# A change to a kernel

A Trainium2 kernel in raw Bass. Each change is traced through the code before it is run; then its result is given, and at the end why.

## The inputs

From the reference program:

~~~python
D_MODEL = 1024
BATCH = 1
SEQ = 1024
DEPTH = 2
GRID_W = 64
CTX_LEN = 256
N_MIXERS = 2
D_INNER = D_MODEL
HEAD_DIM = 64
N_HEADS = D_INNER // HEAD_DIM
N_FGROUPS = 8
FGROUP_DIM = D_INNER // N_FGROUPS
LORA_DECAY = 64
LORA_ICLR = 64
LORA_VRES = 32
N_DIR = 2
N_TSHIFT = 6
N_FOURIER = (DEPTH + 1) // 2
N_RWKV = DEPTH // 2
RMS_EPS = 1e-6
GN_EPS = 64e-5
kernel_name = "fnet_rwkv7_sandwich_adaln_prefix_trunk"
_drawn_inputs = setup_inputs
def setup_inputs(seed: int = 0) -> dict:
    key = jax.random.key(seed)
    ks = iter(jax.random.split(key, 40))
    nrm = lambda shape, s: jax.random.normal(next(ks), shape, jnp.float32) * s
    nv = max(N_RWKV - 1, 0)
    return {
        "x": nrm((BATCH, SEQ, D_MODEL), 1.0),
        "c": nrm((BATCH, D_MODEL), 1.0),
        "ctx": nrm((BATCH, CTX_LEN, D_MODEL), 1.0),
        "c_ctx": nrm((D_MODEL,), 1.0),
        "mod_w": nrm((DEPTH, D_MODEL, 3 * D_MODEL), D_MODEL ** -0.5),
        "mod_b": nrm((DEPTH, 3 * D_MODEL), 0.02),
        "norm_pre": 1.0 + nrm((DEPTH, D_MODEL), 0.05),
        "norm_post": 1.0 + nrm((DEPTH, D_MODEL), 0.05),
        "f_w_in": nrm((N_FOURIER, D_MODEL, 2 * D_INNER), D_MODEL ** -0.5),
        "f_w_mix": nrm((N_FOURIER, N_FGROUPS, FGROUP_DIM, FGROUP_DIM), FGROUP_DIM ** -0.5),
        "f_b_mix": nrm((N_FOURIER, D_INNER), 0.02),
        "f_w_out": nrm((N_FOURIER, D_INNER, D_MODEL), D_INNER ** -0.5),
        "r_mu": jax.random.uniform(next(ks), (N_RWKV, N_TSHIFT, D_MODEL), jnp.float32),
        "r_w_in": nrm((N_RWKV, 4, D_MODEL, D_INNER), D_MODEL ** -0.5),
        "r_w0": jax.random.uniform(next(ks), (N_RWKV, N_DIR, D_INNER), jnp.float32, minval=-3.0, maxval=0.5),
        "r_w1": nrm((N_RWKV, N_DIR, D_MODEL, LORA_DECAY), D_MODEL ** -0.5),
        "r_w2": nrm((N_RWKV, N_DIR, LORA_DECAY, D_INNER), 0.5 * LORA_DECAY ** -0.5),
        "r_a0": nrm((N_RWKV, N_DIR, D_INNER), 0.5),
        "r_a1": nrm((N_RWKV, N_DIR, D_MODEL, LORA_ICLR), D_MODEL ** -0.5),
        "r_a2": nrm((N_RWKV, N_DIR, LORA_ICLR, D_INNER), LORA_ICLR ** -0.5),
        "r_v0": nrm((nv, D_INNER), 0.5),
        "r_v1": nrm((nv, D_MODEL, LORA_VRES), D_MODEL ** -0.5),
        "r_v2": nrm((nv, LORA_VRES, D_INNER), LORA_VRES ** -0.5),
        "r_k_k": 1.0 + nrm((N_RWKV, D_INNER), 0.1),
        "r_k_a": 1.0 + nrm((N_RWKV, D_INNER), 0.1),
        "r_r_k": nrm((N_RWKV, N_HEADS, HEAD_DIM), 0.1),
        "r_ln_w": 1.0 + nrm((N_RWKV, D_INNER), 0.05),
        "r_ln_b": nrm((N_RWKV, D_INNER), 0.01),
        "r_w_out": nrm((N_RWKV, D_INNER, D_MODEL), D_INNER ** -0.5),
    }
def setup_inputs(seed=0):
    import zlib
    import numpy as np
    out = dict(_drawn_inputs(seed))
    spreads = {}
    factors = {'f_b_mix': 3.676, 'r_ln_w': 2.852, 'r_ln_b': 40.768}
    for name, (base, spread) in spreads.items():
        noise = np.random.default_rng([zlib.crc32(name.encode()), seed]).standard_normal(out[name].shape)
        drawn = base * np.exp(spread * noise) if base else spread * noise
        out[name] = __import__('jax').numpy.asarray(drawn.astype(out[name].dtype))
    for name, factor in factors.items():
        out[name] = (out[name] * factor).astype(out[name].dtype)
    return out
~~~

## The kernel

This version passes the check below. Parts that the changes do not touch are left out, as marked.

~~~python
from contextlib import ExitStack
import numpy as np
import concourse.bass as bass
from concourse import mybir
F32 = mybir.dt.float32
I32 = mybir.dt.int32
AX = mybir.AxisListType.X
ALU = mybir.AluOpType
ACT = mybir.ActivationFunctionType
P = 128
D = 1024
KT = D // P
CTX = 256
LAT = 1024
T = CTX + LAT
HD = 64
LORA = 64
NDIR = 2
CH = 128
NCH = T // CH
FG = P
HALF = LAT // 2
# ... lines 23 to 37 left out
def build(nc, A):
    es = ExitStack()
    with es:
# ... lines 41 to 66 left out
        ones = es.enter_context(nc.sbuf_tensor("ones", [P, P], F32))
# ... lines 68 to 108 left out
        with ExitStack() as ph:
            def sb(name, shape):
                return ph.enter_context(nc.sbuf_tensor(name, shape, F32))
# ... lines 112 to 118 left out
            to = sb("time_tab_odd", [P, 2, 2, QUART])
# ... lines 120 to 133 left out
            BZ, BX, BY, BCU, BCZ = 0, 1, 2, 7, 5
# ... lines 135 to 148 left out
            ab = work[:, 0:T].rearrange("p (c e) -> p c e", c=NCH)
# ... lines 150 to 161 left out
            with nc.Block() as block:
                @block.sync
                def _(sp):
# ... lines 165 to 182 left out
                    sp.dma_start(to[:], A["todd"]).then_inc(tl_in, 16)
# ... lines 184 to 201 left out
                def _(g):
# ... lines 203 to 211 left out
                    g.memset(hones[0:HD, 0:HD], 1.0).then_inc(cst, 1)
                    g.wait_ge(cst, 7)
                    g.memset(hones[HD:P, HD:P], 1.0).then_inc(cst, 1)
# ... lines 215 to 229 left out
                def _(act):
# ... lines 231 to 241 left out
                    for g in range(KT):
                        act.wait_ge(cwp, g + 1)
                        act.activation(cw[:, g, :], ps[:, 6 - g % 2 * 4, 0:256], ACT.Copy).then_inc(cwr, 1)
# ... lines 245 to 249 left out
                    def keep(g, name, i, bank):
                        act.wait_ge(p_mm, part_done(g, i))
                        act.activation(part[name][:], ps[:, bank, :], ACT.Copy).then_inc(p_kept, 1)
                    for g in range(KT):
# ... lines 254 to 268 left out
                        act.activation(ub[:, 0:CTX], ps[:, BCU, 0:CTX], ACT.Copy).then_inc(u_out, 1)
# ... lines 270 to 272 left out
                        act.activation(ab[:, 8:10, :], ps[:, 0, 0:2 * P].rearrange("p (c e) -> p c e", c=2), ACT.Copy).then_inc(abx_out, 1)
                        act.activation(am[:], ps[0:1, 0, 2 * P:4 * P], ACT.Copy).then_inc(abx_out, 1)
# ... lines 275 to 277 left out
                        act.activation(qs[:, 0:QUART + 1], ps[:, 6, 0:QUART + 1], ACT.Copy).then_inc(q_out, 1)
                        act.wait_ge(f_mm, g * 5 + 2)
                        act.activation(qs[:, QUART + 1:2 * QUART + 1], ps[:, 7, 0:QUART], ACT.Copy).then_inc(q_out, 1)
                @block.vector
                def _(v):
# ... lines 283 to 324 left out
                    def add(g, last, bank, name, out):
                        v.wait_ge(p_mm, part_done(g, last))
                        v.wait_ge(p_kept, g * 3 + KEPT[name])
                        v.tensor_tensor(out, ps[:, bank, :], part[name][:], ALU.add).then_inc(p_sum, 1)
# ... lines 329 to 331 left out
                    for g in range(KT):
                        lo, hi = ub[:, U0:U0 + HALF], ub[:, U0 + HALF + 1:T + 2][:, ::-1]
# ... lines 334 to 340 left out
                        v.tensor_tensor(ue[:, 0:HALF], lo, hi, ALU.add).then_inc(fold1, 1)
                        v.tensor_copy(ue[:, HALF:HALF + 1], ub[:, U0 + HALF:U0 + HALF + 1]).then_inc(fold1, 1)
                        v.tensor_tensor(uo[:, 1:HALF], lo[:, 1:], hi[:, 1:], ALU.subtract).then_inc(fold1, 1)
                        v.tensor_tensor(uo[:, 0:1], lo[:, QUART:QUART + 1], hi[:, QUART:QUART + 1], ALU.subtract).then_inc(fold1, 1)
# ... lines 345 to 352 left out
                        for q in range(2):
                            v.wait_ge(ab_mm, g * 3 + q + 1)
                            v.tensor_copy(ab[:, 4 * q:4 * q + 4, :], ps[:, 6 + q, :].rearrange("p (c e) -> p c e", c=4)).then_inc(ab_out, 1)
# ... lines 356 to 382 left out
                def _(pe):
# ... lines 384 to 436 left out
                    def product(g, i):
                        bank = {1: BX, 6: BX, 7: BX, 4: BX, 5: BY, 3: BY, 2: BZ}[i]
# ... lines 439 to 453 left out
                        for k in range(4):
# ... lines 455 to 457 left out
                            mm = pe.matmul(ps[:, bank, :], w[:, k, :], x[:, k, :], start=k == 0 and i in (1, 5, 2), stop=k == 3, skip_group_check=True)
                        mm.then_inc(p_mm, 1)
                    pe.wait_ge(cwr, KT)
                    for g in range(KT):
# ... lines 462 to 481 left out
                        time_parts(7, 6, to[:, :, 1, :])
                        time_parts(3, 0, te[:, :, 0, :], True)
                        time_parts(4, 2, to[:, :, 0, :])
# ... lines 485 to 489 left out
                        for c in range(2):
                            pe.matmul(ps[:, 5, 0:CTX], ab[:, 8 + c, :], tc[:, c, :], start=c == 0, stop=False)
# ... lines 492 to 498 left out
        with ExitStack() as ph:
            def sb(name, shape):
                return ph.enter_context(nc.sbuf_tensor(name, shape, F32))
# ... lines 502 to 517 left out
            cols = lambda t: slice(t * P, t * P + P)
            def shift_ctx(v, done, i):
# ... lines 520 to 523 left out
                lo, hi = max(a, 1), min(b, CTX - 1)
                v.tensor_tensor(nbc[:, :, lo:hi], h[:, :, lo - 1:hi - 1], h[:, :, lo + 1:hi + 1], ALU.add).then_inc(done, 1)
                end = 0 if i == 0 else CTX - 1
                from_ = 1 if i == 0 else CTX - 2
                v.tensor_copy(nbc[:, :, end:end + 1], h[:, :, from_:from_ + 1]).then_inc(done, 1)
# ... lines 529 to 533 left out
            with nc.Block() as block:
# ... lines 535 to 606 left out
                def _(act):
# ... lines 608 to 628 left out
                    for c in range(2):
                        for b in range(2):
                            act.activation(postb[:, c, b * 512:b * 512 + 512], ps[:, 4 + 2 * c + b, :], ACT.Copy).then_inc(pb_out, 1)
# ... lines 632 to 734 left out
        with ExitStack() as ph:
            def sb(name, shape):
                return ph.enter_context(nc.sbuf_tensor(name, shape, F32))
            def chunks(t):
                return t.rearrange("p (c t) -> p c t", t=CH)
            w, w2 = sb("w_slab", [P, 2, KT, P]), sb("lora_up", [P, 2, P])
# ... lines 741 to 743 left out
            sa = [unit(3 + 2 * u, 2).rearrange("p (d t) -> p d t", d=NDIR) for u in range(2)]
            ksum = fo[:, 2, 1, 0:LAT]
            sw, vo = [fo[:, 0], fo[:, 1]], sa
# ... lines 747 to 749 left out
            quarter = lambda t, lo, b: t[:, lo:lo + 4, CTX + 512 * b:CTX + 512 * b + 512]
# ... lines 751 to 771 left out
            BX, BY, BZ = (0, 5), (1, 6), (2, 7)
# ... lines 773 to 788 left out
            pair = lambda t: t.rearrange("p (b t) -> p b t", b=2)
            half = lambda h: slice(h * HD, (h + 1) * HD)
# ... lines 791 to 793 left out
            with nc.Block() as block:
                @block.sync
                def _(sp):
                    def load_w(i):
                        sp.dma_start(w[:, i % 2], A["rwin"][i]).then_inc(w_in[i % 2], 16)
                    def load_w2(e):
                        if e >= 2:
                            sp.wait_ge(up_mm, 3 * (e - 1))
                        sp.dma_start(w2[:, e % 2], A["w2a2"][e % KT, :, 1 - e // KT]).then_inc(w2_in[e % 2], 16)
# ... lines 803 to 906 left out
                def _(pe):
                    def block_of(i, bank, b, a, n, src, done, mix0=None):
                        for k in range(KT):
                            if mix0 is not None:
                                pe.wait_ge(mixed, mix0 + b * KT + k + 1)
                            mm = pe.matmul(ps[:, bank, 0:n], (w1t if i is None else w[:, i % 2])[:, k, :], src[:, k, a:a + n], start=k == 0, stop=k == KT - 1)
                        mm.then_inc(done, 1)
                    def up(e, b):
# ... lines 915 to 923 left out
                        for d in range(NDIR):
                            r = slice(d * LORA, (d + 1) * LORA)
                            mm = pe.matmul(ps[:, 6 + d, 0:n], w2[r, e % 2, :], (hida if e < UPW else hidw)[r, a:a + n], start=True, stop=True)
# ... lines 927 to 936 left out
                    def token_major(j):
# ... lines 938 to 942 left out
                        for t, (bank, a) in enumerate(TILES):
                            mm = pe.transpose(ps[:, bank, a:a + P], v_ch(j)[:, t * P:t * P + P], ident[:])
# ... lines 945 to 984 left out
                    def product(q, i):
                        u = q % 2
                        bank = {1: BX, 6: BX, 7: BX, 4: BX, 5: BY, 3: BY, 2: BZ}[i][u]
# ... lines 988 to 1013 left out
                        for k in range(4):
                            if q == 0 and i in (1, 2):
                                pe.wait_ge(mixed, MIX["r"] + 4 * (i - 1) + k + 1)
                            mm = pe.matmul(ps[:, bank, :], weights(k), x[:, k, :], start=k == 0 and i in (1, 5, 2), stop=k == 3, skip_group_check=True)
# ... lines 1018 to 1028 left out
                def _(act):
                    def up_sigmoid(e, b):
# ... lines 1031 to 1041 left out
                        for d in range(NDIR):
                            act.activation((sw, sa)[m][j % 2][:, d, a:a + n], ps[:, 6 + d, 0:n], ACT.Sigmoid,
# ... lines 1044 to 1048 left out
                    def k_block(j, b):
# ... lines 1050 to 1054 left out
                        act.activation(kn[j % 2][:, a:a + n], ps[:, b, 0:n], ACT.Copy).then_inc(k_out, 1)
# ... lines 1056 to 1058 left out
                    def factor(j):
# ... lines 1060 to 1062 left out
                        for d in range(NDIR):
                            act.activation(fo[:, 0, d], sa[j % 2][:, d], ACT.Identity, scale=vcol("k_a", j), bias=kam[:, j:j + 1]).then_inc(am_ready, 1)
# ... lines 1065 to 1069 left out
                    for b, (a, n) in enumerate(BLK):
                        act.wait_ge(ha_mm, b + 1)
                        act.activation(hida[:, a:a + n], ps[:, 3 + b, 0:n], ACT.Copy).then_inc(ha_out, 1)
# ... lines 1073 to 1079 left out
                    for j in range(KT):
                        for b, (a, n) in enumerate(BLK):
# ... lines 1082 to 1093 left out
                            act.activation(v_ch(j)[:, a:a + n], ps[:, b, 0:n], ACT.Copy).then_inc(v_out, 1)
                    def keep(q, name):
# ... lines 1096 to 1105 left out
                        act.activation(part[name], ps[:, (BY if name == "p5" else BX)[q % 2], :], ACT.Copy).then_inc(p_kept, 1)
                    def r_copy(q):
# ... lines 1108 to 1115 left out
                        act.activation(ro[q % 2][1][:, 0:512], ps[:, BX[q % 2], :], ACT.Copy).then_inc(r_out, 1)
# ... lines 1117 to 1165 left out
                def _(v):
# ... lines 1167 to 1174 left out
                    def k_tile(j):
                        n = [0]
                        def count(ins):
                            n[0] += 1
                            ins.then_inc(kk_steps, 1)
                        k_ = kn[j % 2]
                        banks = ((ps[:, 3:5, :], pair(k_[:, 0:1024]), pair(fo[:, 2, 0, 0:1024])),
# ... lines 1182 to 1195 left out
                        for d in range(NDIR):
                            count(v.scalar_tensor_tensor(fo[:, 1, d], fo[:, 2, 0], -1.0, sa[j % 2][:, d], ALU.mult, ALU.mult))
# ... lines 1198 to 1218 left out
                    def add(q, o):
                        u = q % 2
                        last, bank, name = {"11": (2, BZ, "p1"), "12": (3, BY, "u2"), "22": (7, BX, "p5")}[o]
# ... lines 1222 to 1232 left out
                        v.tensor_tensor(out, ps[:, bank[u], :], part[name], ALU.add).then_inc(p_sum, 1)
# ... lines 1234 to 1238 left out
                    def mix_gate(lo, b, i):
                        v.wait_ge(p_mm, part_done(NPAIR - 1, i))
                        cols = slice(CTX + 512 * b, CTX + 512 * b + 512)
                        for k in range(lo, lo + 4):
# ... lines 1243 to 1319 left out
        NL, NH = LAT // P, KT * 2
# ... lines 1321 to 1326 left out
        every = lambda a: a.unsqueeze(2).broadcast_to([P, NH, HD])
        def load_tile(sp, n, y_in, b_in, g_in):
            tok = slice(ORDER[n] * P, ORDER[n] * P + P)
# ... lines 1330 to 1336 left out
        def centre(v, n):
            return v.scalar_tensor_tensor(heads(y[n % 2][:]), every(sm[n % 2][:]), -1.0 / HD, heads(y[n % 2][:]), ALU.mult, ALU.add)
# ... lines 1339 to 1342 left out
        def deviation(act, n):
            return act.activation(sv[n % 2][:], sv[n % 2][:], ACT.Sqrt, scale=1.0 / HD, bias=eps[:, 1:2])
# ... lines 1345 to 1351 left out
        with ExitStack() as ph:
            def sb(name, shape):
                return ph.enter_context(nc.sbuf_tensor(name, shape, F32))
            two = range(2)
            gl, t1 = ([sb(f"{n}{r}", [P] + s) for r in two] for n, s in (("gated", [KT, P]), ("last_scaled_out", [D])))
            x1 = sb("x1", [P, NL, D])
            pd, pb = sb("last_post_diag", [P, KT, P]), sb("last_post_rows", [P, D])
# ... lines 1359 to 1367 left out
            with nc.Block() as block:
                @block.sync
                def _(sp):
                    sp.dma_start(x1[:], x1_d.rearrange("n p d -> p n d")).then_inc(x_in, 16)
# ... lines 1372 to 1376 left out
                    for n, t in enumerate(ORDER):
                        sp.wait_ge(res, n + 1)
                        sp.dma_start(A["out"][t], x1[:, t]).then_inc(st, 16)
# ... lines 1380 to 1412 left out
                def _(act):
# ... lines 1414 to 1436 left out
                    for b in range(2):
                        act.activation(pb[:, b * 512:b * 512 + 512], ps[:, 2 + b, :], ACT.Copy).then_inc(pb_out, 1)
# ... lines 1439 to 1446 left out
                def _(g):
                    post_diag(g, 1, 0, pd[:], pd_ready)
                    for n, t in enumerate(ORDER):
# ... lines 1450 to 1452 left out
                        g.tensor_tensor(x1[:, t], t1[n % 2][:], x1[:, t], ALU.add).then_inc(res, 1)
                @block.vector
                def _(v):
# ... lines 1456 to 1471 left out
                    def gate(n):
                        r = n % 2
                        for i in two:
                            half = slice(i * 4, i * 4 + 4)
# ... lines 1476 to 1483 left out
                    def out(n):
# ... lines 1485 to 1489 left out
                        v.scalar_tensor_tensor(t1[n % 2][:], oband(n), rs[:, n:n + 1], pb[:], ALU.mult, ALU.mult).then_inc(o_used, 1)
# ... lines 1491 to 1498 left out
                        if n + 2 < NL:
                            means(n + 2)
                            norm(n + 2)
CK = 64
LEVELS = (2, 4, 8, 16, 32)
NMASK = 256 + 128 * len(LEVELS)
# ... lines 1505 to 1518 stand in the diff
    n = PER[per]
    full, rest = divmod(cc, NCH)
    return j * sum(n) + (full * sum(n) + sum(n[:rest]) + i)
def mirror(cc):
    c = cc % NCH
    return cc - c + (1 - c if c < 2 else NCH + 1 - c)
def scan(nc, es, sem, ps, A, fe_d, v_d, y_d, w_last, first, ones, gate_st):
    load_tile, both_ways, head_sums, centre, squares, square_sums, deviation, inverse, by_deviation = first
    ph = es.enter_context(ExitStack())
    def sb(name, shape, dt=F32):
        return ph.enter_context(nc.sbuf_tensor(name, shape, dt))
    two = range(2)
    B4 = 2 * NDIR
    own = lambda h: slice(h * HD, (h + 1) * HD)
    other = lambda h: own(1 - h)
# ... lines 1534 to 1537 left out
    mask = sb("mask", [P, NMASK], I32)
    F = [sb(f"feat{s}", [P, 1792]) for s in two]
    cum = [sb(f"cum{s}", [P, B4, CK]) for s in two]
    E1 = [sb(f"decay{l}", [P, 272]) for l in range(SETS)]
    E3 = [sb(f"growth{s}", [P, B4, CK]) for s in two]
    bk = [sb(f"bk{s}", [P, B4, 2, CK]) for s in two]
    ar, NG, XG = ([sb(f"{n}{l}", [P, B4, 3, CK]) for l in range(SETS)] for n in ("ar", "NG", "XG"))
    V = [sb(f"V{l}", [P, B4, CK]) for l in range(SETS)]
# ... lines 1546 to 1552 stand in the diff
    Rs = [sb(f"R{s}", [P, NDIR, CK]) for s in two]
    SP = sb("SP", [P, NDIR, CK])
    S = [sb(f"S{s}", [P, NDIR, CK]) for s in two]
    SA = [sb(f"SA{s}", [P, NDIR, CK]) for s in two]
    Y = [sb(f"Y{s}", [P, B4, CK]) for s in two]
    wl_in = sem("w_last_in")
    y0_in, y0_sum, y0_means, y0_centred, y0_sq, y0_sq_sum, y0_root, y0_inv = (sem(n) for n in (
# ... lines 1560 to 1565 left out
    pa, pb, pr, psa, pst = (sem(n) for n in ("pe_first", "pe_second", "pe_r", "pe_sa", "pe_state"))
    aa, ab, ard, asa, ay = (sem(n) for n in ("act_first", "act_second", "act_r", "act_sa", "act_y"))
    v_first = sem("first_v_products")
    da, db, rm, dst = (sem(n) for n in ("dve_first", "dve_second", "gpsimd_rmask", "dve_state"))
    is_lat = lambda cc: cc % NCH >= 2
    par = lambda cc: cc % 2
    lng = lambda cc: cc % SETS
    pos = lambda b: (b + 2) % B4
    psf = ps[:].rearrange("p b c -> p (b c)")
    row = lambda h, crossed: other(h) if crossed else own(h)
    flat = lambda t: t.rearrange("p b t -> p (b t)")
# ... lines 1577 to 1586 left out
    def gp(rows, bank, b, n):
        return ps[rows, bank, b * 192:b * 192 + n * CK]
    def gall(bank, c0, c1):
        return ps[:, bank, 0:384].rearrange("p (b x) -> p b x", b=2)[:, :, c0 * CK:c1 * CK]
    def gout(t, d, c0, c1):
        return t.rearrange("p b c t -> p b (c t)")[:, 2 * d:2 * d + 2, c0 * CK:c1 * CK]
    def chain(sub, name):
        return ps[:, 6 + sub, REG[name]:REG[name] + 2 * CK].rearrange("p (d t) -> p d t", d=2)
    lev = lambda bank: ps[:, bank, :].rearrange("p (x b t) -> p x b t", x=2, b=B4)
    of_pos = lambda bank, b: lev(bank + b // 2)
    by_pair = lambda t: t.rearrange("p x (k b) t -> p x k (b t)", k=2)
    def pair(bank):
        both = psf[:, bank * 512:bank * 512 + 1280].rearrange("p (k r) -> p k r", k=2)[:, :, 0:512]
        return both.rearrange("p k (x c) -> p x k c", x=2)[:, :, :, 0:128]
    def pair_changed(bank, lo, k):
        by_dir = psf[:, bank * 512 + lo:bank * 512 + lo + 2 * (640 + k)].rearrange("p (d x) -> p d x", d=2)[:, :, 0:2 * CK]
        return by_dir.rearrange("p d (i y) -> p d i y", y=2 * k)[:, :, :, 0:k]
    xcols = lambda s: XU[s].rearrange("p x b t -> p (x b t)")
    def changed(t, k):
        by_dir = t[:, 0:B4 * CK + 2 * k].rearrange("p (d x) -> p d x", d=2)[:, :, 0:2 * CK]
        return by_dir.rearrange("p d (i y) -> p d i y", y=2 * k)[:, :, :, 0:k]
    def runs(t, k):
        return t.rearrange("p (d i x) -> p d i x", d=2, x=k)
    def decays(cc, rows, lo, ds):
        return E1[lng(cc)][rows, lo:lo + 2 * ds].rearrange("p (d x) -> p d x", d=2)
    def before(cc, rows):
        return decays(cc, rows, 0, 134)[:, :, 0:132].rearrange("p d (b y) -> p d b y", y=66)[:, :, :, 0:CK]
    def upto(cc, rows):
        return decays(cc, rows, 1, 132)[:, :, 0:132].rearrange("p d (b y) -> p d b y", y=66)[:, :, :, 0:CK]
    def pend(cc, rows):
        return decays(cc, rows, 64, 69)[:, :, 0:67:66]
    def pend_turn(c, rows, sub):
        lo, step = (64, 135) if sub == 0 else (130, 3)
        return E1[lng(c)][rows, lo:lo + step + 1:step]
    with nc.Block() as block:
        @block.sync
        def _(sp):
            sp.dma_start(tab[:], A["stab"]).then_inc(tab_in, 16)
            def load_f(j, cc):
                s = par(cc)
# ... lines 1627 to 1632 left out
            def load_v(j, cc):
                l = lng(cc)
                chunk_done(sp, j, cc - SETS)
                for h in two:
                    for d, c in ((0, cc), (1, mirror(cc))):
                        sp.dma_start(V[l][other(h), 2 * d:2 * d + 2, :],
                                     v_d[j * NCH + c, :, h * HD:(h + 1) * HD].rearrange("(b s) i -> s b i", b=2)).then_inc(ld_v[l], 16)
            def store_y(j, c):
                s = par(c)
                sp.wait_ge(ay, count("y", j, c, 2))
                for d, cc in ((0, c), (1, mirror(c))):
                    for h in two:
                        a = j * P + h * HD
                        sp.dma_start(y_d[cc - 2, :, d, a:a + HD].rearrange("(b t) v -> t b v", b=2), Y[s][own(h), 2 * d:2 * d + 2, :]).then_inc(y_st[s], 16)
# ... lines 1647 to 1672 left out
        def _(g):
# ... lines 1674 to 1676 left out
            def state_scaled(j, c, sub):
                l = lng(c)
                g.wait_ge(dst, count("two", j, c, sub) + 1)
                g.tensor_tensor(SP[:], S[sub][:], pend_turn(c, slice(0, P), sub).unsqueeze(2).broadcast_to([P, NDIR, CK]), ALU.mult).then_inc(sp_ready, 1)
            def operands(j, cc):
                s, l = par(cc), lng(cc)
                every = slice(0, P)
                fe = lambda rows, lo, x: F[s][rows, lo:lo + 2 * x].rearrange("p (d x) -> p d x", d=2)[:, :, 0:P].rearrange("p d (b t) -> p d b t", b=2)
                g.wait_ge(exp_ready, count("two", j, cc, 2))
                ge(g, pa, count("first", j, cc - 2, PA["g1"]))
                for slot, lo in ((0, 128), (1, 0)):
                    g.tensor_tensor(d4(bk[s][:, :, slot, :]), fe(every, lo, 768), d4(E3[s][:]), ALU.mult).then_inc(op_ready, 1)
# ... lines 1689 to 1691 left out
                g.tensor_tensor(d4(ar[l][:, :, 1, :]), d4(ident.unsqueeze(1).broadcast_to([P, B4, CK])),
                                pend(cc, every).unsqueeze(3).broadcast_to([P, 2, 2, CK]), ALU.mult).then_inc(op_ready, 1)
            def rb_masked(j, cc):
# ... lines 1695 to 1697 left out
                g.tensor_tensor(d4(rb), d4(rb), incl.unsqueeze(2).broadcast_to([P, 2, 2, CK]), ALU.mult).then_inc(rm, 1)
            def last_operand(j, cc):
                s, l = par(cc), lng(cc)
                every = slice(0, P)
# ... lines 1702 to 1718 left out
        def _(act):
# ... lines 1720 to 1722 left out
            def identities():
                for e in [XU1[:, 0]] + [W[k] for k in LEVELS]:
                    act.activation(e, ident.unsqueeze(1).broadcast_to([P, B4, CK]), ACT.Copy).then_inc(msk, 1)
            identities()
            def exps(j, cc):
                s, l = par(cc), lng(cc)
                act.wait_ge(cum_ready, count("two", j, cc, 2))
                chunk_done(act, j, cc - SETS)
                act.activation(E1[l][:, 0:264].rearrange("p (b y) -> p b y", y=66)[:, :, 1:CK + 1], cum[s][:], ACT.Exp, scale=-DECAY).then_inc(exp_ready, 1)
                ge(act, op_ready, count("operands", j, cc - 2, 2))
                act.activation(E3[s][:], cum[s][:], ACT.Exp, scale=DECAY).then_inc(exp_ready, 1)
            def first_at(j, cc, d):
                act.wait_ge(pa, count("first", j, cc, PA[f"g{d}"]))
                act.activation(AT[par(cc)][:, pos(2 * d):pos(2 * d) + 2, :], gall(0, 0, 1), ACT.Copy).then_inc(aa, 1)
            def first_n(j, cc, d):
                n = 3 if is_lat(cc) else 2
                act.activation(gout(NG[lng(cc)], d, 1, n), gall(0, 1, n), ACT.Copy).then_inc(aa, 1)
            def first_u1(j, cc):
                act.wait_ge(da, count("dve_first", j, cc, DA["w2"]))
                act.activation(by_pair(XU1)[:, 1], pair(2)[:, 1], ACT.Copy).then_inc(aa, 1)
            def second_xu(j, cc, k):
                act.wait_ge(db, count("dve_second", j, cc, DB[f"w{2 * k}"]))
                act.activation(by_pair(XU[par(cc)]), pair(2 if k == 2 else 4), ACT.Copy).then_inc(ab, 1)
            def second_x8(j, cc):
# ... lines 1747 to 1753 stand in the diff
                act.activation(changed(xcols(par(cc)), 32), changed(ps[:, 4, :], 32), ACT.Copy).then_inc(ab, 1)
            def r(j, c, sub):
                act.wait_ge(pr, count("two", j, c, sub + 1))
                act.activation(Rs[sub][:], chain(sub, "r"), ACT.Copy).then_inc(ard, 1)
            def sa(j, c, sub):
                act.wait_ge(psa, count("two", j, c, sub + 1))
                act.activation(SA[sub][:], chain(sub, "sa"), ACT.Copy).then_inc(asa, 1)
            def y(j, c, sub):
                if sub == 0:
                    ge(act, y_st[par(c)], j * 256 + (c - 2) // 2 * 64)
                act.wait_ge(pst, count("added", j, c, sub + 1))
                if has_state((c, sub)):
                    act.wait_ge(dst, count("two", j, c, sub) + 2)
                act.activation(turn(sub, Y[par(c)]), chain(sub, "y"), ACT.Copy).then_inc(ay, 1)
            def period(j, c, ahead):
                A_, B_, Q_ = c + 2 >= 0 and (ahead or c + 2 < NCH), c + 1 >= 0 and (ahead or c + 1 < NCH), c >= 0
                if B_:
# ... lines 1771 to 1802 stand in the diff
                    second_xt(j, c + 1)
            for j in range(KT):
                for c in range(0 if j else -3, NCH):
                    period(j, c, j < KT - 1)
            act.wait_ge(y0_centred, 1)
            squares(act, 0).then_inc(y0_sq, 1)
            act.wait_ge(y0_sq_sum, 1)
            deviation(act, 0).then_inc(y0_root, 1)
        @block.vector
        def _(v):
            v.wait_ge(tab_in, 16)
            v.memset(S[0][:], 0.0).then_inc(dst, 1)
            def masks():
                v.wait_ge(mask_in, 16)
                v.tensor_copy(mask[:], maskf[:]).then_inc(mask_ready, 1)
                v.wait_ge(mask_ready, 1)
# ... lines 1819 to 1826 stand in the diff
                ge(v, exp_ready, count("two", j, cc - 2, 2))
                v.tensor_tensor_scan(flat(cum[s][:, 0:2]), restart, F[s][:, 256:384], 0.0, ALU.mult, ALU.add).then_inc(cum_ready, 1)
                v.tensor_tensor_scan(flat(cum[s][:, 2:4])[:, ::-1], restart, F[s][:, 1024:1152][:, ::-1], 0.0, ALU.mult, ALU.add).then_inc(cum_ready, 1)
            def first_mt1(j, cc):
                s = par(cc)
                v.wait_ge(aa, count("act_first", j, cc, AA["at1"]))
                v.copy_predicated(flat(XU1[:, 0]), mask[:, 0:256], flat(AT[s][:])).then_inc(da, 1)
            def first_m1(j, cc):
                v.wait_ge(da, count("dve_first", j, cc, DA["mt1"]))
                v.transpose(flat(M1[:]), flat(XU1[:, 0])).then_inc(da, 1)
            def first_x(j, cc, d):
                n = 3 if is_lat(cc) else 2
                v.wait_ge(pa, count("first", j, cc, PA[f"g{d}"]))
                v.tensor_tensor(gout(XG[lng(cc)], d, 0, n), gall(1, 0, n), xmask[d][:, 0:n * CK].unsqueeze(1).broadcast_to([P, 2, n * CK]), ALU.mult).then_inc(da, 1)
            def first_w2(j, cc):
                v.wait_ge(pa, count("first", j, cc, PA["u1"]))
                masked(2, 2).then_inc(da, 1)
            def first_tt2(j, cc):
                v.wait_ge(da, count("dve_first", j, cc, DA["w2"]))
                v.transpose(flat(TT_first[:]), W_cols[2][:, 0:256]).then_inc(da, 1)
            def second_w(j, cc, k):
                if k == 4:
                    v.wait_ge(pa, count("first", j, cc, PA["l2"]))
                else:
                    v.wait_ge(pb, count("second", j, cc, PB[f"l{k // 2}"]))
                masked(k, 2 if k == 4 else 4).then_inc(db, 1)
# ... lines 1853 to 1864 stand in the diff
                    v.memset(S[0][:], 0.0).then_inc(dst, 1)
                    return
                v.wait_ge(sp_ready, count("state", j, c, sub + 1))
                v.wait_ge(pst, count("added", j, c, sub + 1))
                v.tensor_tensor(S[1 - sub][:], chain(sub, "st"), SP[:], ALU.add).then_inc(dst, 1)
            def period(j, c, ahead):
                A_, B_, Q_ = c + 2 >= 0 and (ahead or c + 2 < NCH), c + 1 >= 0 and (ahead or c + 1 < NCH), c >= 0
                if B_:
                    second_w(j, c + 1, 4)
                    second_tt(j, c + 1, 4)
                if ahead or c + 3 < NCH:
                    cums(j, c + 3)
                if j == 0 and c == -2:
                    masks()
                if A_:
                    first_x(j, c + 2, 0)
                if B_:
                    second_w(j, c + 1, 8)
# ... lines 1883 to 1903 stand in the diff
                for c in range(0 if j else -3, NCH):
                    period(j, c, j < KT - 1)
            v.wait_ge(y0_in, 48)
            both_ways(v, 0).then_inc(y0_sum, 1)
            v.wait_ge(y0_sum, 1)
            head_sums(v, 0).then_inc(y0_means, 1)
            v.wait_ge(y0_means, 1)
# ... lines 1911 to 1919 left out
        def _(pe):
            pairs = [(d, h) for d in range(NDIR) for h in two]
            def products(j, cc, d):
                s, l = par(cc), lng(cc)
                n = 3 if is_lat(cc) else 2
                if d == 0:
                    pe.wait_ge(op_ready, count("operands", j, cc + 1, 0))
                    ge(pe, aa, count("act_first", j, cc - 1, AA["n1"]))
                    ge(pe, da, count("dve_first", j, cc - 1, DA["x1"]))
                else:
                    pe.wait_ge(aa, count("act_first", j, cc, AA["n0"]))
                    pe.wait_ge(da, count("dve_first", j, cc, DA["x0"]))
                for b in two:
                    i = 2 * d + b
                    for h in two:
                        o = own(h)
                        pe.matmul(gp(o, 0, b, n), bk[s][o, i, h, :], ar[l][o, i, 0:n, :], start=True, stop=True)
                    for h in two:
                        o = own(h)
                        mm = pe.matmul(gp(other(h), 1, b, n), bk[s][o, i, 1 - h, :], ar[l][o, i, 0:n, :], start=True, stop=True)
                mm.then_inc(pa, 1)
            def u1(j, cc):
                s = par(cc)
                pe.wait_ge(da, count("dve_first", j, cc, DA["m1"]))
                ge(pe, ab, count("act_second", j, cc - 1, AB["l2"]))
                for b in range(B4):
                    for h in two:
                        o = own(h)
                        mm = pe.matmul(of_pos(2, b)[o, 1, b, :], M1[o, b, :], AT[s][o, b, :], start=True, stop=True)
                mm.then_inc(pa, 1)
            def l2(j, cc):
                pe.wait_ge(da, count("dve_first", j, cc, DA["tt2"]))
                pe.wait_ge(aa, count("act_first", j, cc, AA["u1"]))
                for i in two:
                    for b, crossed in ((i, True), (2 + i, False)):
                        for h in two:
                            o = own(h)
                            mm = pe.matmul(of_pos(2, b)[row(h, crossed), :, b, :], TT_first[o, b, :], XU1[o, :, b, :], start=True, stop=True)
                mm.then_inc(pa, 1)
            def l(j, cc, k):
                s = par(cc)
                pe.wait_ge(db, count("dve_second", j, cc, DB[f"tt{k}"]))
# ... lines 1962 to 1981 stand in the diff
                pe.wait_ge(db, count("dve_second", j, cc, DB["t32"]))
# ... lines 1983 to 1989 stand in the diff
            def following(j, c, sub):
                if sub == 0:
                    return (c, 1)
                return (c + 1, 0) if j < KT - 1 or c + 1 < NCH else None
            def v_of_a(j, nx, d):
                c, sub = nx
                i = at(sub, d)
                for h in two:
                    pe.matmul(chain(sub, "r")[own(h), d, :], XG[lng(c)][other(h), i, 0, :], V[lng(c)][other(h), i, :], start=d == 0, stop=False, skip_group_check=True)
            def v_of_k(j, nx, d):
                c, sub = nx
                i = at(sub, d)
                for h in two:
                    mm = pe.matmul(chain(sub, "st")[own(h), d, :], XG[lng(c)][other(h), i, 1, :], V[lng(c)][other(h), i, :], start=False, stop=False, skip_group_check=True)
                return mm
            def v_of_r(j, nx, d):
                c, sub = nx
                i = at(sub, d)
                for h in two:
                    pe.matmul(chain(sub, "y")[own(h), d, :], XG[lng(c)][other(h), i, 2, :], V[lng(c)][other(h), i, :], start=False, stop=False, skip_group_check=True)
            def v_ready(j, cc):
                pe.wait_ge(ld_v[lng(cc)], j * 128 + (cc // NCH * 128 + 64 + cc % NCH // SETS * 64))
                pe.wait_ge(da, count("dve_first", j, cc, DA["x1"]))
# ... lines 2013 to 2019 left out
            def a_state(j, c, sub):
# ... lines 2021 to 2023 left out
                if is_lat(c):
                    for d, h in pairs:
                        o = own(h)
                        pe.matmul(chain(sub, "y")[o, d, :], ar[lng(c)][o, at(sub, d), 2, :], S[sub][o, d, :], start=False, stop=False, skip_group_check=True)
                for d, h in pairs:
                    o = own(h)
                    mm = pe.matmul(chain(sub, "r")[o, d, :], ar[lng(c)][o, at(sub, d), 0, :], S[sub][o, d, :], start=False, stop=True, skip_group_check=True)
                mm.then_inc(pr, 1)
            def sa(j, c, sub):
                nx = following(j, c, sub)
                pe.wait_ge(ard, count("two", j, c, sub + 1))
                if sub == 0:
                    pe.wait_ge(ab, count("act_second", j, c, AB["xt"]))
                if nx:
                    if nx[1] == 0:
                        v_ready(j, nx[0])
                    ge(pe, ay, count("y", j, c, 1 if is_lat(c) else 0) if sub else count("y", j, c - 1, 2 if is_lat(c - 1) else 0))
                for d in range(NDIR):
                    if nx:
                        v_of_a(j, nx, d)
                    for h in two:
                        o = own(h)
                        mm = pe.matmul(chain(sub, "sa")[o, d, :], XU[par(c)][o, 0, pos(at(sub, d)), :], Rs[sub][o, d, :], start=False, stop=True, skip_group_check=True)
                mm.then_inc(psa, 1)
            def b_state(j, c, sub):
                nx = following(j, c, sub)
                pe.wait_ge(asa, count("two", j, c, sub + 1))
                if is_lat(c) and sub == 0:
                    pe.wait_ge(rm, count("rmask", j, c, 1))
                if not is_lat(c) and nx and is_lat(nx[0]):
                    for d in range(NDIR):
                        v_of_r(j, nx, d)
                for d in range(NDIR):
                    if nx and has_state(nx):
                        v_of_k(j, nx, d)
                    if has_state((c, sub)):
                        for h in two:
                            o = own(h)
                            mm = pe.matmul(chain(sub, "st")[o, d, :], NG[lng(c)][o, at(sub, d), 1, :], SA[sub][o, d, :], start=False, stop=True, skip_group_check=True)
                if is_lat(c):
                    for d in range(NDIR):
                        if nx and is_lat(nx[0]):
                            v_of_r(j, nx, d)
                        for h in two:
                            o = own(h)
                            mm = pe.matmul(chain(sub, "y")[o, d, :], NG[lng(c)][o, at(sub, d), 2, :], SA[sub][o, d, :], start=False, stop=True, skip_group_check=True)
                mm.then_inc(pst, 1)
            def period(j, c, ahead):
                A_, B_, Q_ = c + 2 >= 0 and (ahead or c + 2 < NCH), c + 1 >= 0 and (ahead or c + 1 < NCH), c >= 0
                a, b = c + 2, c + 1
                if A_:
                    products(j, a, 0)
                if Q_:
# ... lines 2077 to 2104 stand in the diff
                    v_alone(j, (0, 0))
            pe.wait_ge(tab_in, 16)
            for j in range(KT):
                for c in range(0 if j else -2, NCH):
                    period(j, c, j < KT - 1)
    ph.close()
def kernel(x, c, ctx, c_ctx, mod_w, mod_b, norm_pre, norm_post, f_w_in, f_w_mix, f_b_mix, f_w_out,
# ... lines 2112 to 2124 left out
    QUART = HALF // 2
# ... lines 2126 to 2135 left out
    s, t = np.arange(P)[:, None] % CK, np.arange(CK)[None, :]
# ... lines 2137 to 2141 left out
    first_cols = lambda k, d: [c for c in range(CK) if c // k % 2 == d]
# ... lines 2143 to 2145 left out
    restart = np.tile(np.arange(P) % CK != 0, (P, 1))
    xcols = [m for d in range(NDIR) for m in (strict[:, d], np.ones((P, CK)), incl[:, d])]
    stab = np.concatenate([s == t] + xcols + [restart], axis=1)
# ... lines 2149 to 2169 left out
~~~

## The check

Each version is built for the chip and then run in the instruction-level simulator with its race detector on. The run must end, and the outputs must be finite and agree with the reference within bounds. A version can fail by a data race, a semaphore race, a deadlock, NaN or inf, wrong values, a read of memory that it has not written, or a refusal by the build. The simulator fills memory that was never written with NaN and refuses most reads of bytes that still belong to an earlier tile.

## Change 1, to the kernel above

~~~diff
--- before.py
+++ after.py
@@ -1505,14 +1505,14 @@
 SETS = 5
 REG = {"r": 0, "st": 128, "sa": 256, "y": 384}
 PA = {"g0": 1, "g1": 2, "u1": 3, "l2": 4}
-PB = {"l4": 1, "l8": 2, "l16": 3, "t32": 4, "mt32": 5}
+PB = {"l4": 1, "l8": 2, "l16": 3, "mt32": 4}
 AA = {"at0": 1, "n0": 2, "at1": 3, "n1": 4, "u1": 5}
 AB = {"l2": 1, "l4": 2, "l8": 3, "l16": 4, "xt": 5}
-DA = {"x0": 1, "mt1": 2, "m1": 3, "x1": 4, "w2": 5, "tt2": 6}
-DB = {"w4": 1, "tt4": 2, "w8": 3, "tt8": 4, "w16": 5, "tt16": 6, "m16": 7, "t32": 8}
+DA = {"x0": 1, "mt1": 2, "m1": 3, "w2": 4, "tt2": 5, "x1": 6}
+DB = {"w4": 1, "tt4": 2, "w8": 3, "tt8": 4, "w16": 5, "tt16": 6, "t32": 10}
 LAT_ONLY = lambda n: [0, 0] + [n] * (NCH - 2)
 PER = {"first": [len(PA)] * NCH, "second": [len(PB)] * NCH, "act_first": [AA["u1"]] * NCH, "act_second": [len(AB)] * NCH,
-       "dve_first": [len(DA)] * NCH, "dve_second": [len(DB)] * NCH, "two": [2] * NCH,
+       "dve_first": [len(DA)] * NCH, "dve_second": [DB["t32"]] * NCH, "two": [2] * NCH,
        "operands": [4, 4] + [5] * (NCH - 2), "rmask": LAT_ONLY(1), "y": LAT_ONLY(2),
        "state": [2] * (NCH - 1) + [1], "added": [2] * NCH}
 def count(per, j, cc, i):
@@ -1546,7 +1546,7 @@
     AT = [sb(f"AT{s}", [P, B4, CK]) for s in two]
     XU1 = sb("first_XU", [P, 2, B4, CK])
     XU = [sb(f"XU{s}", [P, 2, B4, CK]) for s in two]
-    M1, M16, TT_first, TT_second = (sb(n, [P, B4, CK]) for n in ("M1", "M16", "TT_first", "TT_second"))
+    M1, TT_first, TT_second = (sb(n, [P, B4, CK]) for n in ("M1", "TT_first", "TT_second"))
     W_cols = {k: sb(f"W{k}", [P, B4 * CK + 2 * k]) for k in LEVELS}
     blocks = lambda t: t[:, 0:B4 * CK].rearrange("p (b t) -> p b t", b=B4)
     W = {k: blocks(W_cols[k]) for k in LEVELS}
@@ -1747,7 +1747,7 @@
                 act.wait_ge(db, count("dve_second", j, cc, DB["w16"]))
                 act.activation(by_pair(XU[par(cc)])[:, 0], pair(4)[:, 0], ACT.Copy).then_inc(ab, 1)
             def second_x16(j, cc):
-                act.wait_ge(pb, count("second", j, cc, PB["l16"]))
+                act.wait_ge(db, count("dve_second", j, cc, DB["t32"]))
                 act.activation(by_pair(XU[par(cc)])[:, 0], pair(4)[:, 0], ACT.Copy).then_inc(ab, 1)
             def second_xt(j, cc):
                 act.wait_ge(pb, count("second", j, cc, PB["mt32"]))
@@ -1771,32 +1771,31 @@
                     second_xu(j, c + 1, 2)
                 if A_:
                     first_at(j, c + 2, 0)
+                    first_n(j, c + 2, 0)
                 if Q_:
                     r(j, c, 0)
-                if A_:
-                    first_n(j, c + 2, 0)
                 if ahead or c + 3 < NCH:
                     exps(j, c + 3)
-                if Q_:
-                    sa(j, c, 0)
                 if B_:
                     second_xu(j, c + 1, 4)
                 if A_:
                     first_at(j, c + 2, 1)
+                if Q_:
+                    sa(j, c, 0)
                 if B_:
                     second_x8(j, c + 1)
+                if A_:
+                    first_n(j, c + 2, 1)
                 if Q_ and is_lat(c):
                     y(j, c, 0)
                 if Q_:
                     r(j, c, 1)
+                if A_:
+                    first_u1(j, c + 2)
+                if Q_:
+                    sa(j, c, 1)
                 if B_:
                     second_x16(j, c + 1)
-                if A_:
-                    first_n(j, c + 2, 1)
-                if Q_:
-                    sa(j, c, 1)
-                if A_:
-                    first_u1(j, c + 2)
                 if Q_ and is_lat(c):
                     y(j, c, 1)
                 if B_:
@@ -1819,8 +1818,7 @@
                 v.wait_ge(msk, 6)
             def masked(k, bank):
                 lo = 256 + LEVELS.index(k) * 128
-                u = changed(psf[:, bank * 512 + 256:bank * 512 + 512 + 2 * k], k) if k == 32 else pair_changed(bank, 256, k)
-                return v.copy_predicated(changed(W_cols[k], k), runs(mask[:, lo:lo + 128], k), u)
+                return v.copy_predicated(changed(W_cols[k], k), runs(mask[:, lo:lo + 128], k), pair_changed(bank, 256, k))
             def cums(j, cc):
                 s = par(cc)
                 v.wait_ge(ld_f[s], j * 288 + (cc // NCH * 288 + 32 + cc % NCH // 2 * 64))
@@ -1853,12 +1851,12 @@
             def second_tt(j, cc, k):
                 v.wait_ge(db, count("dve_second", j, cc, DB[f"w{k}"]))
                 v.transpose(flat(TT_second[:]), W_cols[k][:, 0:256]).then_inc(db, 1)
-            def second_m16(j, cc):
-                v.wait_ge(ab, count("act_second", j, cc, AB["l16"]))
-                v.transpose(flat(M16[:]), xcols(par(cc))[:, 0:256]).then_inc(db, 1)
             def second_t32(j, cc):
-                v.wait_ge(pb, count("second", j, cc, PB["t32"]))
-                masked(32, 4).then_inc(db, 1)
+                v.wait_ge(pb, count("second", j, cc, PB["l16"]))
+                for h in two:
+                    for k, from_, to in ((0, 32, 0), (1, 0, 32)):
+                        u = of_pos(4, 2 * k)[h * HD + from_:h * HD + from_ + 32, 1, 2 * k:2 * k + 2, to:to + 32]
+                        v.transpose(W[32][h * HD + to:h * HD + to + 32, 2 * k:2 * k + 2, from_:from_ + 32], u).then_inc(db, 1)
             def state(j, c, sub):
                 if c == NCH - 1 and sub == 1:
                     v.wait_ge(pst, count("added", j, c, 2))
@@ -1883,21 +1881,20 @@
                     second_tt(j, c + 1, 8)
                 if A_:
                     first_mt1(j, c + 2)
+                    first_m1(j, c + 2)
+                if B_:
+                    second_w(j, c + 1, 16)
                 if Q_:
                     state(j, c, 0)
                 if B_:
-                    second_w(j, c + 1, 16)
                     second_tt(j, c + 1, 16)
-                if A_:
-                    first_m1(j, c + 2)
-                    first_x(j, c + 2, 1)
-                if B_:
-                    second_m16(j, c + 1)
                 if A_:
                     first_w2(j, c + 2)
                     first_tt2(j, c + 2)
                 if B_:
                     second_t32(j, c + 1)
+                if A_:
+                    first_x(j, c + 2, 1)
                 if Q_:
                     state(j, c, 1)
             for j in range(KT):
@@ -1962,20 +1959,11 @@
                 pe.wait_ge(ab, count("act_second", j, cc, AB[f"l{k // 2}"]))
                 if k == 4:
                     ge(pe, ab, count("act_second", j, cc - 1, AB["xt"]))
-                x = slice(0, 2 if k < 16 else 1)
                 for i in two:
                     for b, crossed in ((i, k == 4), (2 + i, k > 4)):
                         for h in two:
                             at_, to = (own(h), row(h, crossed)) if k == 8 else (row(h, crossed), own(h))
-                            mm = pe.matmul(of_pos(4, b)[to, x, b, :], TT_second[at_, b, :], XU[s][at_, x, b, :], start=True, stop=True)
-                mm.then_inc(pb, 1)
-            def t32(j, cc):
-                s = par(cc)
-                pe.wait_ge(db, count("dve_second", j, cc, DB["m16"]))
-                for b in range(B4):
-                    for h in two:
-                        o = own(h)
-                        mm = pe.matmul(lev(4)[o, 1, b, :], AT[s][o, pos(b), :], M16[o, pos(b), :], start=True, stop=True)
+                            mm = pe.matmul(of_pos(4, b)[to, :, b, :], TT_second[at_, b, :], XU[s][at_, :, b, :], start=True, stop=True)
                 mm.then_inc(pb, 1)
             def mt32(j, cc):
                 s = par(cc)
@@ -1983,7 +1971,7 @@
                 for b in range(B4):
                     for h in two:
                         o = own(h)
-                        mm = pe.matmul(lev(4)[o, 0, pos(b), :], W[32][o, b, :], XU[s][o, 0, pos(b), :], start=True, stop=True)
+                        mm = pe.matmul(lev(4)[o, 0, b, :], W[32][o, b, :], XU[s][o, 0, b, :], start=True, stop=True)
                 mm.then_inc(pb, 1)
             def at(sub, d):
                 return 2 * d + (sub if d == 0 else 1 - sub)
@@ -2077,28 +2065,26 @@
                     a_state(j, c, 0)
                 if B_:
                     l(j, b, 4)
-                if Q_:
-                    sa(j, c, 0)
                 if A_:
                     products(j, a, 1)
                 if Q_:
-                    b_state(j, c, 0)
+                    sa(j, c, 0)
                 if B_:
                     l(j, b, 8)
+                if Q_:
+                    b_state(j, c, 0)
+                if A_:
+                    u1(j, a)
                 if Q_:
                     a_state(j, c, 1)
                 if B_:
                     l(j, b, 16)
-                if A_:
-                    u1(j, a)
                 if Q_:
                     sa(j, c, 1)
-                if B_:
-                    t32(j, b)
+                if A_:
+                    l2(j, a)
                 if Q_:
                     b_state(j, c, 1)
-                if A_:
-                    l2(j, a)
                 if B_:
                     mt32(j, b)
                 if j == 0 and c == -1:
~~~

### Trace

1. The diff, hunk by hunk.
- Tables: `PB` loses `t32` (`mt32` becomes 4). `DA` moves `x1` to 6. `DB` drops `m16` and sets `t32` to 10. `dve_second` counts 10 a chunk.
- Buffers: `M16` goes.
- ACT `second_x16` waits on `db` at `t32`, not `pb` at `l16`. It touches `XU` and PSUM banks 4 and 5.
- ACT `period`: `first_n`, `sa`, `first_u1` and `second_x16` move.
- DVE `masked` loses the k == 32 form.
- DVE `second_m16` goes. `second_t32` becomes four transposes from banks 4 and 5 into `W[32]`.
- DVE `period` is reordered.
- PE `l` writes both x halves for k = 16. `t32` goes.
- PE `mt32` uses index `b` on all operands instead of `pos(b)` on the X side.
- PE `period` is reordered.

2. Do the counts match the issue orders?
- DVE `first` order: x0, mt1, m1, w2, tt2, x1, matching `DA` 1 to 6.
- DVE `second` order: w4, tt4, w8, tt8, w16, tt16 (6), then 2 heads x 2 tuples = 4 transposes, reaching 10 = `DB["t32"]`. `PER` takes 10.
- PE `second`: l4, l8, l16, mt32 = 1 to 4.
- ACT `first`: at0, n0, at1, n1, u1 = 1 to 5.
- ACT `second`: xu2, xu4, x8, x16, xt = 1 to 5.
The counts close.

3. Can the new orders deadlock? Take a middle period, c = 5, b = 6, a = 7.
- PE `l(6, 8)` needs tt8 and xu4. DVE tt8 precedes mt1(7), and ACT xu4 follows only r(5,0) and exps.
- DVE mt1(7) needs at1, which follows products(7,1). That is issued before `sa(5,0)`.
- DVE w16(6) needs l8. `state(5,0)` needs b_state(5,0), issued right after l8. tt16 then follows.
- PE `u1(7)` needs m1(7), which stands before w16 on DVE.
- `a_state(5,1)` can follow `state(5,0)`. `l(6,16)` needs tt16 and x8, and x8 needs w16 and the earlier `sa(5,0)`.
- ACT `first_u1(7)` needs w2(7), which needs PE u1(7), already issued.
- `sa(5,1)` calls `v_ready(j, 6)`, which needs x1(6) from the period before. `l2(7)` needs tt2 and u1 of 7.
- DVE t32(6) needs l16, and x1(7) needs only g1.
No cycle appears in the printed lines.

4. Is the new `W[32]` right in index and orientation? `mt32` computes `W[32].T @ X`, so `W[32]` must hold the transpose of I + masked U. `pos(b) = (b+2) % 4` puts direction 0 at positions 2, 3 and direction 1 at 0, 1. For k = 1 the source is rows 0:32, columns 32:64, and the destination is rows 32:64, columns 0:32. That is the transposed upper block, right for direction 0, because `sa` applies `XU.T`. For k = 0 the lower block is handled in the mirrored way. The remaining blocks keep the identity written by `identities`. Each transpose is 32 rows by 32 columns for each of two positions, which is the DVE's 32x32 form. The output `lev(4)[o, 0, b, :]` is in position order and matches `changed(..., 32)`: columns 0:32 of positions 0, 1 and 32:64 of positions 2, 3. This closes.

5. Does `W[32]` get overwritten while still read? The next chunk's transposes wait for `pb` at `l16`, which PE issues after the previous `mt32`. TensorE matmuls complete in program order, as the Trainium skill's TensorE page says, so this closes.

6. What orders PE `mt32` against ACT `second_x16`? Line numbers fix the body of `mt32`. The PE hunk ends at old line 1981 (`s = par(cc)`), line 1982 is `pe.wait_ge(db, count("dve_second", j, cc, DB["t32"]))`, and line 1983 begins `for b in range(B4)`. So its single wait is `db` at `t32`.
Before the change, DVE `second_m16` waited for `ab` at `l16`, which is x16's increment. PE `t32` followed m16, DVE t32 followed that, and `mt32` followed in turn. So x16 was finished before `mt32` through the chain.
The change removes that chain. Now x16 waits on `db` at `t32` and `mt32` waits on the same value, so both become ready at one moment. What other wait on PE could cover x16?
- `l(b, 16)` waits for `ab` at l8, value 3 of the chunk, and x16 is value 4.
- `b_state(c,1)` waits for `asa`, from ACT `sa(c,1)`, which stands before `second_x16` in the ACT order.
- `l2(a)` waits for `aa` at u1, also before x16.
None covers it.

7. What bytes collide? x16 executes `act.activation(by_pair(XU[par(cc)])[:, 0], pair(4)[:, 0], ACT.Copy)`. It writes `XU[s]` with x = 0 and reads banks 4 and 5. `mt32` reads `XU[s][o, 0, b, :]` and writes `lev(4)[o, 0, b, :]` in bank 4. Thus there is an unordered SBUF write against a read, and an unordered PSUM read against a TensorE write of the same bank and quadrants. The PSUM page of the Trainium skill says that two engines on one bank and quadrant at once collide and that the hardware does not arbitrate.
First trip, j = 0, c = -1, b = 0: `Q_` is false, so PE has after l16 only `l2(1)` and then `mt32(0)` on `db` >= 10. ACT reaches x16(0) on `db` >= 10. At c = 0, b = 1 both wait for 20. In the last period with B_ (j = 7, c = 8, b = 9) the pair recurs. The hazard is in every chunk.

8. Is U valid for the new `l(16)`? It reads `XU[s][at_, :, b, :]`, x = 1 included. The last writer of x = 1 is `second_xu(.., 4)`, which copies l4's output. `second_x8` copies `by_pair(...)[:, 0]` from `pair(4)[:, 0]`. Is index 0 the x half? `first_u1` copies `[:, 1]` right after `u1` wrote only `[o, 1, b, :]`, so it is. The U of l8 therefore never reaches `XU`, and l16 multiplies U from one level too early. For positions 2, 3, l8 also crosses the heads' rows, and l16 reads x = 1 from `row(h, True)`, where the uncrossed U of the other head lies. The block transposed into `W[32]` is finite but wrong. This is a second, independent fault.

9. Remaining places. PE `u1(a)` writes banks 2 and 3 after `ab` at l2 of b, and m1(a) stands after w4(b) on DVE, so both readers are done. x16 against the DVE transposes in banks 4 and 5 is ordered by its new wait. `products(a+1, 0)` waits for x1(a) at its new value 6. These close.

10. Two faults stand. The missing order between `second_x16` and `mt32` holds in every chunk from j = 0, c = -1, with no semaphore path between them, so the race detector should meet it first. The stale U would show as wrong values only at the comparison of outputs. The forecast is a data race.

Verdict before the run: it fails with a data race (chance of passing: 3 in 100).

### Result

The version failed with a data race.

~~~text
RaceCondition: Single-core race (core 0)
READ(XU0) without proper synchronization with prior op WRITE(XU0) which is Activation instruction #521, but this READ is only synchronized with Activation instructions through #520.
Prior Instruction I-7598 : ACT Activation wait:S[dve_second]>=10 out=[dt.float32@XU0_set:[[512, 128], [1, 256]]] in=[dt.float32@ps_set+2048:[[4096, 128], [640, 2], [1, 128]], 0, 1, 0] func=ActivationFunctionType.Copy  update:S[act_second]++1
Current Instruction I-13724 :  PE Matmult wait:S[dve_second]>=10 out=[dt.float32@ps_set+2048:[[4096, 64], [1, 64]]] in=[dt.float32@XU0_set:[[512, 64], [1, 64]], dt.float32@W32_set:[[320, 64], [1, 64]]] start_tensor_calc=True stop_tensor_calc=True tile_size=(64, 64) tile_position=(0, 0) 
~~~

## Trying a fix

Steps 6 and 7 found this: Activation #521, I-7598, is `second_x16`, and I-13724 is `mt32`. Both wait only for `dve_second` >= 10. `mt32` must also wait for `AB["l16"]`. Step 8's stale U needs `second_x8` to copy both halves.

~~~diff
--- before.py
+++ after.py
@@ -1746,5 +1746,5 @@
             def second_x8(j, cc):
                 act.wait_ge(db, count("dve_second", j, cc, DB["w16"]))
-                act.activation(by_pair(XU[par(cc)])[:, 0], pair(4)[:, 0], ACT.Copy).then_inc(ab, 1)
+                act.activation(by_pair(XU[par(cc)]), pair(4), ACT.Copy).then_inc(ab, 1)
             def second_x16(j, cc):
                 act.wait_ge(db, count("dve_second", j, cc, DB["t32"]))
@@ -1969,4 +1969,5 @@
                 s = par(cc)
                 pe.wait_ge(db, count("dve_second", j, cc, DB["t32"]))
+                pe.wait_ge(ab, count("act_second", j, cc, AB["l16"]))
                 for b in range(B4):
                     for h in two:
~~~

The new wait orders `mt32` after the copy into `XU` and its read of banks 4 and 5. The copy needs the transposes and nothing that PE issues from this `mt32` on, so no cycle arises. The wider `second_x8` has the shape of `second_xu` at 4, keeps its single increment, and is awaited by `l(16)`. The risk left is a hidden fault in the reordered periods or in left-out waits; the printed lines show none, so a pass is likely. Chance of passing: 87 in 100.

The patched version passed the check.

The run confirms that the two hunks together pass, with correct outputs; it was not run on a chip. The patch cures the race: the copy finishes before `mt32` reads `XU` and writes bank 4. It gives up only an overlap of the two that was never safe, and keeps every part of the change. Neither hunk was tested alone, so the run does not prove the need for the wider `second_x8`. The printed lines show no other place to mend.

## Why change 1 failed

The deciding rule is that engines are ordered only through semaphores, as the overview page of the Trainium skill says: two waits released by one increment of a third engine order nothing between them. Before the change, `second_m16` waited for `AB["l16"]`, and PE `t32`, DVE `t32` and `mt32` followed it. A chip could meet this fault: `mt32` could multiply the old X, and the two could collide in bank 4.

The second fault has its own rule: a product may read a half only after a copy has moved the current value there.

The trace in hindsight. The forecast was right. Steps 6 and 7 decided it: the equal waits, the lost m16 chain, and the pair in chunk 0.

Step 3 is false in "ACT xu4 follows only r(5,0) and exps": `second_xu(6, 2)`, `first_at(7, 0)` and `first_n(7, 0)` also stand before it. The finding of no cycle does not hang on it.

The second fault of step 8 is mended in the patched version, whose `second_x8` copies `pair(4)` whole. That the wait alone would leave wrong values follows from the code and is likely, but no run tested it. The split in `pair`, `"p k (x c) -> p x k c"`, puts x right after p, so `[:, 0]` selects x = 0.

To carry over. When a stage between a copy and its consumer is removed, check which wait had ordered the two engines. If copy and consumer now wait for one value of a third engine, and no other wait orders one after the other, they are unordered; and if a later product reads one more half, check that the copy before it moves that half.
